# A change to a kernel

A Trainium2 kernel in raw Bass. Each change is traced through the code before it is run; then its result is given, and at the end why.

## The inputs

From the reference program:

~~~python
D_MODEL = 1024
BATCH = 1
SEQ = 256
DEPTH = 2
GRID_W = 64
CTX_LEN = 256
N_MIXERS = 2
N_HEADS = 16
HEAD_DIM = D_MODEL // N_HEADS
NA_KH = 8
NA_KW = 16
NA_QCB = NA_KW
NA_KCB = 2 * NA_KW
WA_KV_HEADS = 4
WA_GROUPS = N_HEADS // WA_KV_HEADS
WA_WINDOW = 128
WA_BLOCK = 128
D_FF = 2816
FFN_RES = 0.5
ROPE_BASE = 10000.0
N_MOD = 9
ALPHA = (2 * DEPTH) ** 0.25
BETA = (8 * DEPTH) ** -0.25
LN_EPS = 1e-5
NEG_INF = -1e30
N_NA_LAYERS = (DEPTH + 1) // 2
N_WA_LAYERS = DEPTH // 2
SGU_HEADS = 4
SGU_HEAD_DIM = 64
SGU_W = SGU_HEADS * SGU_HEAD_DIM
CHUNK = 128
FNET_GROUPS = 4
FNET_GROUP_DIM = 64
FNET_W = FNET_GROUPS * FNET_GROUP_DIM
MLA_HEADS = 4
QK_NOPE_DIM = 128
QK_ROPE_DIM = 64
QK_DIM = QK_NOPE_DIM + QK_ROPE_DIM
V_DIM = 128
Q_LORA = 256
KV_LORA = 128
MLA_W = MLA_HEADS * V_DIM
Q_BLOCK = 128
ROPE_THETA = 10000.0
OFF_U = 0
OFF_V = OFF_U + SGU_W
OFF_F = OFF_V + SGU_W
OFF_Q = OFF_F + FNET_W
OFF_KV = OFF_Q + Q_LORA
OFF_KR = OFF_KV + KV_LORA
N_EXPERTS = 16
EPS = 1e-6
def setup_inputs(seed=0):
    out = dict(first_inputs(seed))
    for name, value in second_inputs(seed + 1).items():
        if name != "x":
            out[name + "_2"] = value
    return out
def setup_inputs(seed=0):
    import zlib
    import numpy as np
    out = dict(_drawn_inputs(seed))
    spreads = {}
    factors = {'ctx': 3.528,
     'b_mod': 7.356,
     'na_rpb': 8.0,
     'wa_sinks': 8.0,
     'ctx_2': 3.392,
     'b_ada_2': 4.233,
     'sgu_norm_2': 8.0,
     'b_sgu_2': 8.0,
     'q_lora_norm_2': 8.0,
     'kv_lora_norm_2': 8.0,
     'q_norm_2': 8.0,
     'k_norm_2': 8.0}
    for name, (base, spread) in spreads.items():
        noise = np.random.default_rng([zlib.crc32(name.encode()), seed]).standard_normal(out[name].shape)
        drawn = base * np.exp(spread * noise) if base else spread * noise
        out[name] = __import__('jax').numpy.asarray(drawn.astype(out[name].dtype))
    for name, factor in factors.items():
        out[name] = (out[name] * factor).astype(out[name].dtype)
    return out
~~~

## The kernel

This version passes the check below. Parts that the changes do not touch are left out, as marked.

~~~python
from contextlib import ExitStack, contextmanager
import numpy as np
import concourse.bass as bass
from concourse import mybir
F32 = mybir.dt.float32
F32R = mybir.dt.float32r
ALU = mybir.AluOpType
ACT = mybir.ActivationFunctionType
AXX = mybir.AxisListType.X
ds = bass.ds
P = 128
D = 1024
KD = D // P
S = 256
C = 256
T = S + C
LAT, CTX = slice(0, S), slice(S, T)
GROUPS = (LAT, CTX)
DEPTH = 2
# ... lines 20 to 22 left out
GRID_W = 64
ROWS = S // GRID_W
HEADS = 16
HD = 64
NA_KH, NA_KW = 8, 16
RPB_PAD = 48
RPB_W = 2 * NA_KW - 1 + 2 * RPB_PAD
# ... lines 30 to 108 left out
class Counts:
    def __init__(self, sems, start=()):
        self.sems, self.n, self.var, self.last = sems, dict(start), {}, None
    def sem(self, key):
        return self.sems[key.split(":")[0]]
    def value(self, key, more=0):
        return self.n.get(key, 0) + self.var.get(key, 0) + more
    def next(self, key, k=1):
        self.n[key] = self.n.get(key, 0) + k
        return self.sem(key), self.value(key)
    def peek(self, key, more=0):
        return self.sem(key), self.value(key, more)
    def filled(self, b):
        return self.sems[f"bank_ready{b}"], self.value(f"bank_read{b}")
    def mark(self, key, k=1):
        self.last = self.next(key, k)
        return self.last[0], k
    @contextmanager
    def loop(self, eng, reps, strides):
# ... lines 128 to 131 left out
        before = dict(self.n)
        with eng.Fori(0, reps) as i:
            self.var = {key: i * k for key, k in strides.items()}
            yield i
            self.settle(eng)
        self.var = {}
        for key, n in self.n.items():
            grown = n - before.get(key, 0)
            assert grown == strides.get(key, 0), (key, grown)
            self.n[key] = before.get(key, 0) + grown * reps
    def settle(self, eng):
        if self.last is not None:
            eng.wait_ge(*self.last)
        self.last = None
SEMS = (
    [f"raw_full{r}" for r in range(RING)]
    + ["hi_ready", "split_ready", "units_done"]
    + [f"bank_ready{b}" for b in range(8)]
# ... lines 150 to 159 stand in the diff
FIRST_BLOCKS = 6
RIDERS = (12, 18, 12, 12)
def ffn_loops(blocks):
    yield "up", 0, 0, 1, None
    done = 0
    for half, (_, nf) in enumerate(HALVES):
        for kind, first, reps in (("up", 1 - half, nf // 2), ("down", 0, KD // 2)):
            take = min(blocks - done, reps - first)
            if take:
                yield kind, half, first, take, done
                done += take
            if reps - first > take:
                yield kind, half, first + take, reps - first - take, None
N_LOADS = DEPTH + 4 + 2 + 1 + 2 + 1 + 6 + 4
def build(nc, a, out):
# ... lines 175 to 189 left out
    xhi = new("xhi", [P, KD, T], F32R)
    xlo = new("xlo", [P, KD, T], F32R)
# ... lines 192 to 198 left out
    tmp = new("tmp", [P, 4, T])
# ... lines 200 to 202 left out
    eps_ln, eps_rms = small[:, 61:62], small[:, 62:63]
    sinks, nsinks = small[:, 8:24], small[:, 24:40]
    KB = 1024
# ... lines 206 to 222 left out
    px = at("px", [P, 10, T], F32, big)
    vtok = at("vtok", [P, 4, 2 * P], F32, big + 20 * KB)
    fd = at("fd", [P, 4, 4 * P], F32, big + 24 * KB)
    wsT = at("wsT", [P, 4, P], F32, big + 32 * KB)
    qn = at("qn", [P, 4, T], F32, big + 20 * KB)
    qr = at("qr", [P, 2, T], F32, big + 28 * KB)
    kn = at("kn", [P, 4, T], F32, big + 32 * KB)
    kr = at("kr", [P, 2, T], F32, big + 40 * KB)
    vt = at("vt", [P, 4, T], F32, big + 44 * KB)
    sq = at("sq", [P, 6, T], F32, big + 52 * KB)
# ... lines 233 to 254 left out
    def tab(name, *cols):
        at0, w = lay[name]
        return tables[:, at0:at0 + w] if not cols else tables[:, at0 + cols[0]:at0 + cols[1]]
    def v(name, i=0, n=None):
        tile, row, cnt = VEC[name]
        return vec[:, tile, row + i:row + i + (cnt - i if n is None else n)]
# ... lines 261 to 264 left out
    with ExitStack() as ctx:
        s = {name: ctx.enter_context(nc.semaphore(name)) for name in SEMS}
        bank = [ctx.enter_context(nc.psum_tensor(f"bank{b}", [P, T], F32)) for b in range(8)]
        block = ctx.enter_context(nc.Block())
        BANKS = {f"bank_read{b}": 1 for b in range(8)}
        def heads_pair_plan(wa, buf=0):
            items, pvs, outs = [], {}, {}
            group = 0
            for qq in range(2 if wa else 1):
                for e in range(2):
                    rows = slice(e * HD, (e + 1) * HD)
                    for g in range(1 if wa else 2):
                        for tt in range(2):
                            t = 2 * g + tt
                            items.append(dict(
                                nk=4 if g == 0 else 2, key0=0 if g == 0 else S,
                                ops=[(qS[rows, qq, t * P:(t + 1) * P], kS[rows, 0 if g == 0 else S:T])],
                                bias=(None if g else (tab("ident"), tab("wa_mask", tt * S, (tt + 1) * S)) if wa
# ... lines 283 to 301 left out
        def mla_plan(ctx_too):
            items, pvs, outs = [], {}, {}
            group = 0
            for hh in range(MLA_HEADS):
                rows = slice(hh % 2 * HD, hh % 2 * HD + HD)
# ... lines 307 to 326 left out
        def _(sp):
            n = Counts(s)
            unit_no = [0]
            def unit(src, width):
# ... lines 331 to 334 left out
                dst = raw[:, slot, 0:kt * cols].rearrange("p (k c) -> p k c", k=kt)
# ... lines 336 to 343 left out
            def up_down(w_in, w_out, blocks, w, first):
# ... lines 345 to 347 left out
                for kind, half, start, reps, m in ffn_loops(blocks):
                    f0, nf = HALVES[half]
                    with n.loop(sp, reps, dict(split_ready=4 if m is None else 8)) as i:
                        for q in range(4):
                            if m is not None:
                                unit(view[q][:, :, ds(i * 512 + (first + m) * 512, 512)], 1024)
                            if kind == "up":
                                f, part = q // 2, q % 2
                                unit(wi[:, :, ds(i * 256 + ((f0 + 2 * start + f) * P + part * FF), P)], 1024)
                            else:
                                d, part = q // 2, q % 2
# ... lines 359 to 370 left out
            for name in ("c", "c_ctx", "c_2", "c_ctx_2"):
                tile, row, cnt = VEC[name]
                src = a[name] if name in ("c_ctx", "c_ctx_2") else a[name][0]
# ... lines 374 to 438 left out
        def _(pe):
# ... lines 440 to 444 left out
            def acquire(b):
                pe.wait_ge(*n.next(f"bank_read{b}:free"))
            def evacuated(b):
                pe.wait_ge(*n.peek(f"bank_read{b}:free", 1))
# ... lines 449 to 519 left out
            def up_down(cols, blocks):
                before = input_tiles()
                for kind, half, start, reps, m in ffn_loops(blocks):
# ... lines 523 to 528 left out
                    with n.loop(pe, reps, loop):
# ... lines 530 to 534 left out
                        for q in range(4):
# ... lines 536 to 540 left out
                            else:
                                b, part = q // 2, q % 2
# ... lines 543 to 571 left out
            def attend(plan, where=BLOCK1, out_bank=7, started=None, coming=()):
                items, pvs, outs, out_cols = plan
                prob, pT, values, out_hi, out_lo = where
                def score(m):
# ... lines 576 to 586 left out
                    mm.then_inc(s[f"bank_ready{b}"], 1)
# ... lines 588 to 591 left out
                for m, it in enumerate(items):
# ... lines 593 to 600 left out
                    for pv in pvs.get(m, ()):
# ... lines 602 to 605 left out
                        rows, cols = pv["out"]
# ... lines 607 to 609 left out
                        if pv["done"]:
                            mm.then_inc(s[f"bank_ready{out_bank}"], 1)
# ... lines 612 to 621 left out
            mm.then_inc(s["bank_ready4"], 1)
            for k in range(KD):
# ... lines 624 to 627 left out
                mm.then_inc(s[f"bank_ready{b}"], 1)
            pe.wait_ge(*n.next("cond_ready"))
            for l in range(DEPTH):
                ctx_too = l < DEPTH - 1
# ... lines 632 to 652 left out
                else:
                    four = [(0, slice(0, T)), (1, slice(0, T)), (2, LAT), (3, LAT)]
                    def key_head(coming):
# ... lines 656 to 661 left out
                        for j, (b, x) in enumerate(((0, kS[:, LAT]), (2, qS[:, 0, LAT]), (3, qS[:, 1, LAT]))):
# ... lines 663 to 665 left out
                            pe.matmul(bank[rb][:, LAT], tab("rot"), x, start=True, stop=True).then_inc(s[f"bank_ready{rb}"], 1)
                        pe.wait_ge(*n.next("q_ready", 3))
                        pe.wait_ge(*n.peek("bank_read6:free", 1))
# ... lines 669 to 673 left out
                    loop = {"split_ready:use": 4, "bank_read0:free": 1, "bank_read1:free": 1, "bank_read2:free": 1,
                            "bank_read3:free": 1, "bank_read4:free": 4 + 2, "bank_read5:free": 4 + 1, "bank_read6:free": 8 + 1,
                            "bank_read7:free": 2, "p_ready": 8, "q_ready": 3}
# ... lines 677 to 680 left out
                layer_norm(cols)
                up_down(cols, RIDERS[2 * l + 1])
                layer_norm(cols)
            def small_product(b, pairs, o=slice(0, T), rows=slice(0, P), acq=True, ready=True):
                if acq:
                    acquire(b)
                for j, (lhs, rhs) in enumerate(pairs):
                    mm = pe.matmul(bank[b][rows, o], lhs, rhs, start=(j == 0), stop=(j == len(pairs) - 1), skip_group_check=True)
                if ready:
                    mm.then_inc(s[f"bank_ready{b}"], 1)
            def rms_stat(cols):
                acquire(5)
                for k in range(KD):
# ... lines 694 to 699 stand in the diff
                acquire(b)
                for t in range(2):
                    mm = pe.transpose(bank[b][:, t * P:(t + 1) * P], xtok[:, t, k * P:(k + 1) * P], tab("ident"))
                mm.then_inc(s[f"bank_ready{b}"], 1)
            for l in range(DEPTH):
                ctx_too = l < DEPTH - 1
# ... lines 706 to 735 stand in the diff
                    if tt == 0:
                        evacuated(5)
                    for i in range(2):
                        o = bank[b][:, i * S:(i + 1) * S]
# ... lines 740 to 764 stand in the diff
                    for e in range(2):
                        c0 = (2 * i + e) * QK_DIM + QK_NOPE
                        small_product(6 + i, [(wuq[:, k, c0:c0 + QK_ROPE], px[:, 6 + k, cols]) for k in range(2)], cols,
                                      slice(e * HD, (e + 1) * HD), e == 0, e == 1)
                for hh in range(4):
                    small_product(6 + hh % 2, [(wukv[:, hh * S:hh * S + P], px[:, 8, :])])
                for tt in range(4):
                    v_cols = wukv[:, :].rearrange("p (h c) -> p h c", c=S)[:, :, P:S]
                    small_product(6 + tt % 2, [(px[:, 8, tt * P:(tt + 1) * P], v_cols)])
# ... lines 774 to 784 stand in the diff
                attend(mla_plan(ctx_too), BLOCK2)
                for k in range(4):
                    pe.wait_ge(*n.next("x_ready"))
                evacuated(7)
                with n.loop(pe, 2, {"split_ready:use": 4, **{f"bank_read{b}:free": 1 for b in range(4)}}):
                    for b in range(4):
                        acquire(b)
                        product(b, unit(), KD, 0, xhi, xlo, cols, True, True)
                rms_stat(cols)
                pe.wait_ge(*n.next("moe_in_ready", KD))
                small_product(4, [(wr[:, k, :], hm[:, k, cols]) for k in range(KD)], cols, slice(0, N_EXP))
                for tt in tts:
                    for half in range(2):
                        b = 6 + half
                        acquire(b)
                        for j in range(4):
                            mm = pe.transpose(bank[b][:, j * P:(j + 1) * P], hm[:, half * 4 + j, tt * P:(tt + 1) * P], tab("ident"))
                        mm.then_inc(s[f"bank_ready{b}"], 1)
                    if tt == 0:
                        evacuated(4)
# ... lines 805 to 808 left out
                pe.wait_ge(*n.next("softmax_in"))
# ... lines 810 to 812 left out
                mm.then_inc(s["bank_ready4"], 1)
# ... lines 814 to 824 left out
                for g in range(len(tts) // 2):
                    for c2 in range(2):
# ... lines 827 to 832 left out
                        mm.then_inc(s[f"bank_ready{b}"], 1)
# ... lines 834 to 842 left out
                def turn():
# ... lines 844 to 848 left out
                    mm.then_inc(s["bank_ready4"], 1)
# ... lines 850 to 871 left out
                pe.wait_ge(*n.next("y_loaded", 16 * 2 * len(tts)))
                for k in range(KD):
# ... lines 874 to 879 left out
                    mm.then_inc(s[f"bank_ready{b}"], 1)
            pe.wait_ge(*n.next("h_ready", 7))
            for t in range(2):
                for half in range(2):
# ... lines 884 to 888 left out
                    mm.then_inc(s[f"bank_ready{b}"], 1)
        @block.scalar
        def _(act):
# ... lines 892 to 894 left out
            def own():
                if n.last is not None:
                    act.wait_ge(*n.last)
            def passed():
                act.sem_inc(s["act_passed"], 1)
            def split():
# ... lines 901 to 907 left out
                act.activation(whi[:, slot, :], raw[:, slot, :], ACT.Copy).then_inc(*n.mark("hi_ready"))
# ... lines 909 to 915 left out
            def condition(name):
                tile, row, cnt = VEC[name]
                src = vec[:, tile, row:row + 2 * KD].rearrange("p (g k) -> p k g", g=2)
                own()
                act.activation(cs[:, :, :], src, ACT.Silu).then_inc(*n.mark("cs_ready"))
# ... lines 921 to 965 left out
            def layer_norm(cols):
# ... lines 967 to 970 left out
                act.wait_ge(*n.filled(5))
                act.activation(tmp[:, 0, cols], bank[5][:, cols], ACT.Sqrt, bias=eps_ln).then_inc(*n.mark("bank_read5"))
# ... lines 973 to 979 left out
            def attend(plan, out_tile, where=BLOCK1, out_bank=7, after=lambda m: None):
                items, pvs, outs, out_cols = plan
                prob, pT, values, out_hi, out_lo = where
                def exp(m):
# ... lines 984 to 990 left out
                    if it["sink"]:
                        own()
                        passed()
                        act.activation(small[:, 4 + m % 2:5 + m % 2], sinks[:, ds(it["qhead"] + out_tile(0) * 2, 1)], ACT.Exp,
                                       bias=small[:, m % 2:m % 2 + 1]).then_inc(*n.mark("sink_exp"))
                exp(0)
                exp(1)
                for m, it in enumerate(items):
                    act.wait_ge(*n.filled(6))
                    src = bank[6][:, 0:it["nk"] * P].rearrange("p (k q) -> p k q", q=P)
                    act.activation(pT[:, it["pg"], 0:it["nk"], it["tt"] * P:(it["tt"] + 1) * P], src, ACT.Copy)\
                        .then_inc(*n.mark("bank_read6"))
# ... lines 1003 to 1005 left out
                    for qq in outs.get(m, ()):
                        act.wait_ge(*n.filled(out_bank))
# ... lines 1008 to 1024 left out
            for l in range(DEPTH):
                ctx_too = l < DEPTH - 1
# ... lines 1027 to 1036 left out
                if l == 0:
                    units(3)
                    for pair in range(KD):
                        more = pair < KD - 1
                        act.activation(qS[:, 0, :], bank[0][:, :], ACT.Copy, scale=HD ** -0.5).then_inc(*n.mark("bank_read0"))
                        n.next("bank_read1")
                        act.activation(vF[:, :], bank[2][:, :], ACT.Copy).then_inc(*n.mark("bank_read2"))
# ... lines 1044 to 1047 left out
                else:
                    def key_head(i, k):
                        act.activation(kS[:, :], bank[0][:, :], ACT.Copy).then_inc(*n.mark("bank_read0"))
                        act.activation(vF[:, :], bank[1][:, :], ACT.Copy).then_inc(*n.mark("bank_read1"))
# ... lines 1052 to 1072 left out
            def rms_stat(cols):
                act.wait_ge(*n.next("h_ready"))
                for k in range(KD):
                    act.activation(hm[:, k, cols], h[:, k, cols], ACT.Square).then_inc(*n.mark("squared"))
                act.wait_ge(*n.filled(5))
                act.activation(tmp[:, 0, cols], bank[5][:, cols], ACT.Sqrt, bias=eps_rms).then_inc(*n.mark("bank_read5"))
            def square(j, x, c):
                act.activation(sq[:, j, c], x, ACT.Square).then_inc(*n.mark("squared"))
            def root(b, j, c):
                act.wait_ge(*n.filled(b))
                act.activation(tmp[:, j, c], bank[b][:, c], ACT.Sqrt, bias=eps_rms).then_inc(*n.mark(f"bank_read{b}"))
            def copy(b, dst, src):
                act.wait_ge(*n.filled(b))
                act.activation(dst, src, ACT.Copy).then_inc(*n.mark(f"bank_read{b}"))
            n.next("h_ready", 7)
            for b in (4, 5):
                n.next(f"bank_read{b}", 4)
            for l in range(DEPTH):
                ctx_too = l < DEPTH - 1
                cols = slice(0, T) if ctx_too else LAT
                tts = range(4 if ctx_too else 2)
                rms_stat(slice(0, T))
                input_of(hm, None, lambda k, g: mcol(2 + l, 0, k, g), slice(0, T))
                for j in range(10):
                    units(1)
                    c = cols if j < 8 else slice(0, T)
                    act.activation(px[:, j, c], bank[j % 4][:, c], ACT.Gelu_apprx_tanh if j < 4 else ACT.Copy)\
                        .then_inc(*n.mark(f"bank_read{j % 4}"))
                own()
# ... lines 1102 to 1121 stand in the diff
                    copy(6 + i, qr[:, i, cols], bank[6 + i][:, cols])
                for b in (6, 7):
                    n.next(f"bank_read{b}", 4)
                own()
                for hh in range(4):
# ... lines 1127 to 1143 stand in the diff
                        units(1)
                        n.next(f"bank_read{b}")
                rms_stat(cols)
                input_of(hm, None, lambda k, g: mcol(2 + l, 3, k, g), cols, False)
                n.next("bank_read4")
                for tt in tts:
                    for b in (6, 7):
                        copy(b, htok[:, tt, (b - 6) * 512:(b - 5) * 512], bank[b][:, :])
                    if tt == 0:
                        n.next("bank_read5")
                act.wait_ge(*n.next("logits_moved"))
                nt = len(tts)
                act.activation(aff[:, 0:nt, :], aff[:, 0:nt, :], ACT.Exp).then_inc(*n.mark("softmax_exp"))
                for b in (4, 5):
                    n.next(f"bank_read{b}")
                for g in range(nt // 2):
                    for k in range(KD):
                        b = 4 + k % 4
                        if k % 2:
                            copy(b, xsT[:, k, :, g * CAP:(g + 1) * CAP], bank[b][:, :].rearrange("p (e s) -> p e s", s=CAP))
# ... lines 1164 to 1168 left out
                def tokens(e):
                    passed()
                    act.activation(est[:, :, 0:64].unsqueeze(2), xsT[:, :, ds(e, 1), :], ACT.Copy).then_inc(*n.mark("est_hi"))
                def hidden_high():
                    act.wait_ge(*n.filled(4))
# ... lines 1174 to 1176 left out
                def gate(turned):
                    units(4)
                    act.activation(tmp[0:64, 0, :], bank[0][64:P, :], ACT.Copy).then_inc(*n.mark("gate_low"))
                    n.next("bank_read0")
                    act.wait_ge(*n.next("gate_in"))
                    act.activation(tmp[0:64, 1, :], tmp[0:64, 1, :], ACT.Silu).then_inc(*n.mark("gate_ready"))
                    if turned:
                        hidden_high()
                def up():
                    units(4)
                    act.activation(tmp[0:64, 2, :], bank[1][64:P, :], ACT.Copy).then_inc(*n.mark("up_low"))
                    n.next("bank_read1")
                def down():
                    units(4)
                    act.wait_ge(*n.next("y_free"))
                    for half in range(2):
                        act.activation(ysb[0:64, half * 512:(half + 1) * 512], bank[2 + half][64:P, :], ACT.Copy).then_inc(*n.mark("y_low"))
# ... lines 1194 to 1219 left out
        def _(dve):
# ... lines 1221 to 1223 left out
            dve.sem_inc(s["split_ready"], RING)
            def own():
                if n.last is not None:
                    dve.wait_ge(*n.last)
# ... lines 1228 to 1248 left out
            def mod_columns(b, m, j):
                dve.wait_ge(*n.filled(b))
# ... lines 1251 to 1260 left out
            def finish_mods(m, first, blocks, bias, plus_one=(), halved=()):
# ... lines 1262 to 1264 left out
                dve.tensor_tensor(x, x, b.unsqueeze(2).broadcast_to([P, 4 * blocks, 2]), ALU.add).then_inc(*n.mark("dve"))
# ... lines 1266 to 1270 left out
            def low(k):
                dve.wait_ge(*n.next("xhi_ready"))
                dve.tensor_tensor(xlo[:, k, :], hm[:, k, :], xhi[:, k, :].bitcast(F32), ALU.subtract).then_inc(*n.mark("x_ready"))
# ... lines 1274 to 1332 left out
                            dve.tensor_tensor(lo, x, hi.bitcast(F32), ALU.subtract).then_inc(*n.mark("hidden_ready"))
# ... lines 1334 to 1336 left out
                dve.sem_inc(*n.mark("h_ready"))
            def layer_norm(cols, l, j, then=None, finish=None):
# ... lines 1339 to 1341 left out
                dve.tensor_copy(tmp[:, 1, cols], bank[4][:, cols]).then_inc(*n.mark("bank_read4"))
# ... lines 1343 to 1348 left out
                if then:
                    m, shift, scale = then
                    bias = v("ln_b", i, KD).unsqueeze(2).broadcast_to([P, KD, 2])
# ... lines 1352 to 1383 left out
            def attend(plan, out_tile, where=BLOCK1, out_bank=7, started=None, after=lambda m: None):
# ... lines 1385 to 1397 left out
                def normalise(m):
# ... lines 1399 to 1406 left out
                    dve.reciprocal(total, total).then_inc(*n.mark("dve"))
                    own()
                    x = prob[:, m % 2, 0:it["nk"] * P]
                    dve.tensor_scalar(x, x, total, None, ALU.mult).then_inc(*n.mark("p_ready"))
# ... lines 1411 to 1426 left out
            def rotate(b, x):
                dve.wait_ge(*n.filled(b))
                own()
                dve.tensor_tensor(tmp[:, 1, LAT], bank[b][:, LAT], tab("sin"), ALU.mult).then_inc(*n.mark(f"bank_read{b}"))
                own()
                dve.tensor_tensor(x, x, tab("cos"), ALU.mult).then_inc(*n.mark("dve"))
                own()
                dve.tensor_tensor(x, x, tmp[:, 1, LAT], ALU.add).then_inc(*n.mark("q_ready"))
            def out_projection(cols, m):
# ... lines 1436 to 1444 left out
                dve.sem_inc(*n.mark("h_ready"))
            dve.memset(cond[:, :, :].bitcast(F32), 0.0).then_inc(*n.mark("dve"))
            dve.memset(eps_ln, LN_EPS).then_inc(*n.mark("dve"))
            dve.memset(eps_rms, RMS_EPS).then_inc(*n.mark("dve"))
            dve.wait_ge(*n.filled(4))
            own()
            dve.tensor_copy(vec[:, :, :], bank[4][:, :].rearrange("p (j c) -> p j c", c=P)).then_inc(*n.mark("bank_read4"))
            own()
            dve.tensor_scalar(nsinks[:, :], sinks[:, :], -1.0, None, ALU.mult).then_inc(*n.mark("vec_ready"))
            for k in range(KD):
                b = 5 + k % 2
                dve.wait_ge(*n.filled(b))
# ... lines 1457 to 1462 left out
            for l in range(DEPTH):
                ctx_too = l < DEPTH - 1
# ... lines 1465 to 1476 left out
                if l == 0:
                    units(3)
                    for pair in range(KD):
# ... lines 1480 to 1483 left out
                        def values():
                            dve.wait_ge(*n.filled(6))
                            dve.tensor_copy(vS[:, :, :], bank[6][:, :].rearrange("p (t c) -> p t c", c=P)).then_inc(*n.mark("bank_read6"))
# ... lines 1487 to 1489 left out
                else:
                    def key_head(i, k):
                        for b in range(4):
                            n.next(f"bank_read{b}")
                        dve.wait_ge(*n.filled(6))
                        own()
                        dve.tensor_copy(vS[:, :, 0:HD], bank[6][:, :].rearrange("p (t c) -> p t c", c=P)[:, :, 0:HD])\
                            .then_inc(*n.mark("bank_read6"))
# ... lines 1498 to 1518 left out
            def rms_modulate(m, scale, cols, split_too):
                own()
                dve.sem_inc(*n.mark("h_ready"))
                groups = [(g, c) for g, c in enumerate(GROUPS) if c.start < cols.stop]
                dve.wait_ge(*n.next("bank_read5"))
                own()
                dve.reciprocal(tmp[:, 1, cols], tmp[:, 0, cols]).then_inc(*n.mark("dve"))
                own()
                def scaled(k):
                    for g, c in groups:
                        dve.scalar_tensor_tensor(hm[:, k, c], h[:, k, c], mcol(m, scale, k, g), tmp[:, 1, c], ALU.mult, ALU.mult)\
                            .then_inc(*n.mark("scaled" if (g, c) == groups[-1] else "dve"))
                if split_too:
                    scaled_and_low(scaled)
                else:
                    for k in range(KD):
                        scaled(k)
            def copy(b, dst, src, key=None):
                dve.wait_ge(*n.filled(b))
                own()
                dve.tensor_copy(dst, src).then_inc(*n.mark(key or f"bank_read{b}"))
# ... lines 1540 to 1549 stand in the diff
            own()
            dve.sem_inc(*n.mark("h_ready"))
            for k in range(KD):
                b = 4 + k % 2
                copy(b, h[:, k, CTX], bank[b][:, 0:S])
            for l in range(DEPTH):
                ctx_too = l < DEPTH - 1
                cols = slice(0, T) if ctx_too else LAT
                tts = range(4 if ctx_too else 2)
                nt = len(tts)
                rms_modulate(2 + l, 1, slice(0, T), True)
# ... lines 1561 to 1577 stand in the diff
                    for i in range(2):
# ... lines 1579 to 1619 stand in the diff
                more = 1 if ctx_too else 0
                with n.loop(dve, 2, strides(dve=4 * more, **{f"bank_read{b}": 1 for b in range(4)})) as i:
                    for b in range(4):
                        units(1)
                        residual(b, 2 + l, 2, i * 4 + b, cols)
                rms_modulate(2 + l, 4, cols, False)
                copy(4, tmp[0:N_EXP, 0, cols], bank[4][0:N_EXP, cols])
                copy(5, aff[:, 0:nt, :], bank[5][:, 0:nt * N_EXP].rearrange("p (t e) -> p t e", e=N_EXP))
                for b in (6, 7):
                    n.next(f"bank_read{b}", nt)
                A = aff[:, 0:nt, :]
                peak, total = pos[:, 0, 0:nt], pos[:, 1, 0:nt]
                own()
                dve.tensor_reduce(peak, A, AXX, ALU.max).then_inc(*n.mark("dve"))
                own()
                dve.tensor_tensor(A, A, peak.unsqueeze(2).broadcast_to([P, nt, N_EXP]), ALU.subtract).then_inc(*n.mark("logits_moved"))
                dve.wait_ge(*n.next("softmax_exp"))
                dve.tensor_reduce(total, A, AXX, ALU.add).then_inc(*n.mark("dve"))
                own()
                dve.reciprocal(total, total).then_inc(*n.mark("dve"))
                own()
                dve.tensor_tensor(A, A, total.unsqueeze(2).broadcast_to([P, nt, N_EXP]), ALU.mult).then_inc(*n.mark("softmax_in"))
                copy(4, tmp[0:N_EXP, 1, cols], bank[4][0:N_EXP, cols])
                for g in range(nt // 2):
# ... lines 1644 to 1656 left out
                    dve.tensor_tensor(place, place, taken, ALU.mult).then_inc(*n.mark("dve"))
# ... lines 1658 to 1660 left out
                for tt in tts:
                    own()
                    dve.tensor_tensor(oh[:, tt, :, :], pos[:, tt, :].unsqueeze(2).broadcast_to([P, N_EXP, CAP]),
                                      tab("slots").unsqueeze(1).broadcast_to([P, N_EXP, CAP]), ALU.is_equal).then_inc(*n.mark("dve"))
# ... lines 1665 to 1681 left out
                dve.sem_inc(*n.mark("slots_used"))
# ... lines 1683 to 1686 left out
                def hidden_low():
                    dve.wait_ge(*n.next("hidT_hi"))
                    dve.tensor_tensor(hidT[:, :, 64:P], bank[4][:, 0:256].rearrange("p (j c) -> p j c", c=64),
                                      hidT[:, :, 0:64].bitcast(F32), ALU.subtract).then_inc(*n.mark("bank_read4"))
                def gate(turned):
# ... lines 1692 to 1694 left out
                    dve.tensor_tensor(tmp[0:64, 1, :], bank[0][0:64, :], tmp[0:64, 0, :], ALU.add).then_inc(*n.mark("bank_read0"))
                    own()
                    dve.sem_inc(*n.mark("gate_in"))
                    if turned:
                        hidden_low()
                def up():
                    units(4)
                    dve.wait_ge(*n.next("up_low"))
                    dve.tensor_tensor(tmp[0:64, 2, :], bank[1][0:64, :], tmp[0:64, 2, :], ALU.add).then_inc(*n.mark("bank_read1"))
                    dve.wait_ge(*n.next("gate_ready"))
                    own()
                    dve.tensor_tensor(hid[0:64, :], tmp[0:64, 1, :], tmp[0:64, 2, :], ALU.mult).then_inc(*n.mark("hid_ready"))
                def down():
# ... lines 1708 to 1713 left out
                    dve.sem_inc(*n.mark("slots_used"))
# ... lines 1715 to 1732 left out
                for k in range(KD):
                    b = 4 + k % 4
                    dve.wait_ge(*n.filled(b))
                    residual(b, 2 + l, 5, k, cols)
                own()
                dve.sem_inc(*n.mark("h_ready"))
            for t in range(2):
                for half in range(2):
                    b = 4 + half
                    dve.wait_ge(*n.filled(b))
# ... lines 1743 to 1745 left out
            dve.sem_inc(*n.mark("out_ready"))
        @block.gpsimd
        def _(pool):
# ... lines 1749 to 1751 left out
            pool.wait_ge(*n.next("x_ready", 2 * KD))
            n.next("bank_read7", RIDERS[0])
            rpb = a["rpb"]
            with n.loop(pool, 2, dict(bank_read7=4, bias_loaded=8 * 64, bias_ready=8)) as i:
                for f in range(4):
                    pool.wait_ge(*n.peek("bank_read7", -1))
                    for e in range(2):
                        for t in range(2):
                            for r2 in range(2):
# ... lines 1761 to 1763 left out
                                rows = rpb[ds(head, 1), row0:row0 + ROWS, 0:GRID_W]
                                src = bass.AP(rpb.tensor, rows.offset, [[1, GRID_W], [RPB_W, ROWS], [1, GRID_W]])
# ... lines 1766 to 1816 left out
~~~

## The check

Each version is built for the chip and then run in the instruction-level simulator with its race detector on. The run must end, and the outputs must be finite and agree with the reference within bounds. A version can fail by a data race, a semaphore race, a deadlock, NaN or inf, wrong values, a read of memory that it has not written, or a refusal by the build. The simulator fills memory that was never written with NaN and refuses most reads of bytes that still belong to an earlier tile.

## Change 1, to the kernel above

~~~diff
--- before.py
+++ after.py
@@ -150,10 +150,10 @@
     + [f"bank_read{b}" for b in range(8)]
     + ["act", "dve", "pe_passed", "act_passed",
        "zeroed", "inputs_loaded", "vec_ready", "cs_ready", "cond_ready", "mod_ready",
-       "out_ready", "hm_ready", "scaled", "xhi_ready", "x_ready", "hidden_ready", "h_ready",
+       "out_ready", "hm_ready", "scaled", "inverse_ready", "xhi_ready", "x_ready", "hidden_ready", "h_ready",
        "centered", "squared", "max_ready", "p_ready", "ao_hi", "stored",
        "bias_loaded", "bias_ready", "sink_ready", "sink_exp",
-       "small_loaded", "ctx_loaded", "moe_in_ready", "norm_ready", "q_ready", "ya_ready", "logits_moved", "softmax_in", "softmax_exp",
+       "small_loaded", "ctx_loaded", "moe_in_ready", "q_ready", "ya_ready", "logits_moved", "softmax_in", "softmax_exp",
        "slots_ready", "slots_used", "est_hi", "est_ready", "gate_low", "gate_in", "gate_ready", "up_low", "hid_ready", "hidT_hi",
        "y_low", "y_stored", "y_free", "y_loaded"]
 )
@@ -694,6 +694,8 @@
                     pe.wait_ge(*n.next("squared"))
                     mm = pe.matmul(bank[5][:, cols], tab("mean_d"), hm[:, k, cols], start=(k == 0), stop=(k == KD - 1))
                 mm.then_inc(s["bank_ready5"], 1)
+            def row_of(part):
+                return tab("ident")[:, 32 * part:32 * part + 1].broadcast_to([P, P])
             pe.wait_ge(*n.next("ctx_loaded", 16))
             for k in range(KD):
                 b = 4 + k % 2
@@ -706,30 +708,51 @@
                 cols = slice(0, T) if ctx_too else LAT
                 tts = range(4 if ctx_too else 2)
                 rms_stat(slice(0, T))
+                def fourier(i):
+                    b = 4 + i
+                    for g in range(len(tts) // 2):
+                        for part in range(2):
+                            for t in range(2):
+                                mm = pe.matmul(bank[b][:, g * S:(g + 1) * S], fd[:, 2 * g + t, i * S + part * P:i * S + (part + 1) * P],
+                                               tab("dft_n", (2 * part + t) * S, (2 * part + t + 1) * S),
+                                               start=(part + t == 0), stop=(part + t == 2), skip_group_check=True)
+                    mm.then_inc(s[f"bank_ready{b}"], 1)
                 first_products(range(3), cols, input_tiles())
                 for j in range(3, 10):
                     acquire(j % 4)
                     product(j % 4, unit(), KD, 0, xhi, xlo, cols if j < 8 else slice(0, T), True, True)
                 pe.wait_ge(*n.next("small_loaded", 5 * 16))
-                for b, tiles, m in ((4, 2, "mean_256"), (5, 2, "mean_256"), (6, 1, "mean_128")):
-                    c = slice(0, T) if b == 6 else cols
-                    acquire(b)
+                acquire(4)
+                for part, (tiles, m) in enumerate(((2, "mean_256"), (2, "mean_256"), (1, "mean_128"))):
+                    c = slice(0, T) if part == 2 else cols
                     for j in range(tiles):
                         pe.wait_ge(*n.next("squared"))
-                        mm = pe.matmul(bank[b][:, c], tab(m), sq[:, 2 * (b - 4) + j, c], start=(j == 0), stop=(j == tiles - 1))
-                    mm.then_inc(s[f"bank_ready{b}"], 1)
+                        mm = pe.matmul(bank[4][32 * part:32 * part + 32, c], tab(m)[:, 0:32], sq[:, 2 * part + j, c],
+                                       start=(j == 0), stop=(j == tiles - 1), skip_group_check=True)
+                mm.then_inc(s["bank_ready4"], 1)
                 acquire(7)
                 for hh in range(4):
                     mm = pe.transpose(bank[7][:, hh * P:(hh + 1) * P], wsgu[:, hh, :], tab("ident"))
                 mm.then_inc(s["bank_ready7"], 1)
-                pe.wait_ge(*n.next("norm_ready", 5))
+                for tt in tts:
+                    b = 6 + tt % 2
+                    acquire(b)
+                    for i in range(2):
+                        mm = pe.matmul(bank[b][:, i * S:(i + 1) * S], px[:, 4 + i, tt * P:(tt + 1) * P], tab("dft_d"),
+                                       start=True, stop=True, skip_group_check=True)
+                    mm.then_inc(s[f"bank_ready{b}"], 1)
+                pe.wait_ge(*n.next("inverse_ready"))
+                for part in range(3):
+                    small_product(5 + part, [(row_of(part)[0:96, :], tmp[0:96, 0, slice(0, T) if part == 2 else cols])],
+                                  slice(0, T) if part == 2 else cols)
+                acquire(4)
+                fourier(0)
                 for tt in tts:
                     b = 4 + tt % 2
                     acquire(b)
                     for i in range(2):
                         mm = pe.transpose(bank[b][:, i * P:(i + 1) * P], px[:, 2 + i, tt * P:(tt + 1) * P], tab("ident"))
                     mm.then_inc(s[f"bank_ready{b}"], 1)
-                evacuated(7)
                 for tt in tts:
                     b = 4 + tt % 2
                     acquire(b)
@@ -740,25 +763,8 @@
                         pe.matmul(o, vtok[:, tt, i * P:(i + 1) * P], wsT[:, 2 * i:2 * i + 2, :], start=True, stop=False, skip_group_check=True)
                         mm = pe.matmul(o, tab("ones")[0:1, :], bsgu[0:1, i * S:(i + 1) * S], start=False, stop=True, skip_group_check=True)
                     mm.then_inc(s[f"bank_ready{b}"], 1)
-                for tt in tts:
-                    b = 6 + tt % 2
-                    acquire(b)
-                    for i in range(2):
-                        mm = pe.matmul(bank[b][:, i * S:(i + 1) * S], px[:, 4 + i, tt * P:(tt + 1) * P], tab("dft_d"),
-                                       start=True, stop=True, skip_group_check=True)
-                    mm.then_inc(s[f"bank_ready{b}"], 1)
-                evacuated(6)
-                evacuated(7)
-                for i in range(2):
-                    b = 4 + i
-                    acquire(b)
-                    for g in range(len(tts) // 2):
-                        for part in range(2):
-                            for t in range(2):
-                                mm = pe.matmul(bank[b][:, g * S:(g + 1) * S], fd[:, 2 * g + t, i * S + part * P:i * S + (part + 1) * P],
-                                               tab("dft_n", (2 * part + t) * S, (2 * part + t + 1) * S),
-                                               start=(part + t == 0), stop=(part + t == 2), skip_group_check=True)
-                    mm.then_inc(s[f"bank_ready{b}"], 1)
+                acquire(5)
+                fourier(1)
                 for hh in range(4):
                     small_product(6 + hh % 2, [(wuq[:, k, hh * QK_DIM:hh * QK_DIM + P], px[:, 6 + k, cols]) for k in range(2)], cols)
                 for i in range(2):
@@ -774,11 +780,19 @@
                 for side in range(2):
                     c = slice(0, T) if side else cols
                     pe.wait_ge(*n.next("squared", 5 if side else 6))
+                    acquire(4 + side)
                     for hh in range(4):
                         r = sq[:, 4, c] if side else sq[:, 4 + hh // 2, c]
                         m = "half0" if side else f"half{hh % 2}"
-                        small_product(4 + hh, [(tab("mean_192"), sq[:, hh, c]), (tab(m), r)], c)
-                pe.wait_ge(*n.next("norm_ready", 8 + 8))
+                        small_product(4 + side, [(tab("mean_192")[:, 0:32], sq[:, hh, c]), (tab(m)[:, 0:32], r)], c,
+                                      slice(32 * hh, 32 * hh + 32), False, hh == 3)
+                for side in range(2):
+                    c = slice(0, T) if side else cols
+                    pe.wait_ge(*n.next("inverse_ready"))
+                    for hh in range(4):
+                        small_product(4 + hh, [(row_of(hh), tmp[:, side, c])], c)
+                for j in range(4):
+                    evacuated(4 + j)
                 for j, x in enumerate((qr[:, 0, LAT], qr[:, 1, LAT], kr[:, 0, LAT], kr[:, 1, LAT])):
                     small_product(4 + j, [(tab("rot"), x)], LAT)
                 pe.wait_ge(*n.next("q_ready", 4))
@@ -1102,20 +1116,28 @@
                 for j, t in enumerate((2, 3, 6, 7, 8)):
                     c = cols if t < 8 else slice(0, T)
                     square(j, px[:, t, c], c)
-                for j in range(3):
-                    root(4 + j, j, slice(0, T) if j == 2 else cols)
+                act.wait_ge(*n.filled(4))
+                if ctx_too:
+                    act.activation(tmp[0:96, 0, :], bank[4][0:96, :], ACT.Sqrt, bias=eps_rms[0:96, :]).then_inc(*n.mark("bank_read4"))
+                else:
+                    act.activation(tmp[64:96, 0, CTX], bank[4][64:96, CTX], ACT.Sqrt, bias=eps_rms[64:96, :]).then_inc(*n.mark("act"))
+                    act.activation(tmp[0:96, 0, LAT], bank[4][0:96, LAT], ACT.Sqrt, bias=eps_rms[0:96, :]).then_inc(*n.mark("bank_read4"))
                 n.next("bank_read7")
                 for tt in tts:
+                    copy(6 + tt % 2, fd[:, tt, :], bank[6 + tt % 2][:, :])
+                for b in (5, 6, 7):
+                    n.next(f"bank_read{b}")
+                act.wait_ge(*n.filled(4))
+                act.activation(xhi[:, 2, cols], bank[4][:, cols], ACT.Copy).then_inc(*n.mark("xhi_ready"))
+                n.next("bank_read4")
+                for tt in tts:
                     n.next(f"bank_read{4 + tt % 2}", 2)
-                for tt in tts:
-                    copy(6 + tt % 2, fd[:, tt, :], bank[6 + tt % 2][:, :])
+                act.wait_ge(*n.filled(5))
+                act.activation(xhi[:, 3, cols], bank[5][:, cols], ACT.Copy).then_inc(*n.mark("xhi_ready"))
+                n.next("bank_read5")
                 act.wait_ge(*n.next("ya_ready"))
                 for i in range(2):
                     act.activation(xhi[:, i, cols], px[:, i, cols], ACT.Copy).then_inc(*n.mark("xhi_ready"))
-                for i in range(2):
-                    act.wait_ge(*n.filled(4 + i))
-                    act.activation(xhi[:, 2 + i, cols], bank[4 + i][:, cols], ACT.Copy).then_inc(*n.mark("xhi_ready"))
-                    n.next(f"bank_read{4 + i}")
                 for hh in range(4):
                     copy(6 + hh % 2, qn[:, hh, cols], bank[6 + hh % 2][:, cols])
                 for i in range(2):
@@ -1127,17 +1149,15 @@
                     square(hh, qn[:, hh, cols], cols)
                 for i in range(2):
                     square(4 + i, qr[:, i, cols], cols)
-                for hh in range(4):
-                    root(4 + hh, hh, cols)
-                act.wait_ge(*n.next("norm_ready", 5 + 8))
+                root(4, 0, cols)
+                for b in (6, 7):
+                    act.wait_ge(*n.peek(f"bank_read{b}"))
                 for hh in range(4):
                     square(hh, kn[:, hh, :], slice(0, T))
                 square(4, px[:, 9, :], slice(0, T))
-                for hh in range(4):
-                    root(4 + hh, hh, slice(0, T))
-                n.next("norm_ready", 8)
+                root(5, 1, slice(0, T))
                 for b in range(4, 8):
-                    n.next(f"bank_read{b}")
+                    n.next(f"bank_read{b}", 3)
                 attend(mla_plan(ctx_too), lambda hh: 4 + hh, BLOCK2)
                 with n.loop(act, 2, strides(**{f"bank_read{b}": 1 for b in range(4)})):
                     for b in range(4):
@@ -1540,10 +1560,7 @@
             def inverse(b, j, c):
                 dve.wait_ge(*n.next(f"bank_read{b}"))
                 own()
-                dve.reciprocal(tmp[:, j, c], tmp[:, j, c]).then_inc(*n.mark("dve"))
-            def normed(dst, src, weight, root, key="norm_ready"):
-                own()
-                dve.scalar_tensor_tensor(dst, src, weight, root, ALU.mult, ALU.mult).then_inc(*n.mark(key))
+                dve.reciprocal(tmp[:, j, c], tmp[:, j, c]).then_inc(*n.mark("inverse_ready"))
             for name in ("qn", "qr"):
                 own()
                 dve.tensor_scalar(v(name), v(name), QK_DIM ** -0.5, None, ALU.mult).then_inc(*n.mark("dve"))
@@ -1561,17 +1578,35 @@
                 for j in range(10):
                     units(1)
                     n.next(f"bank_read{j % 4}")
-                for j in range(3):
-                    inverse(4 + j, j, slice(0, T) if j == 2 else cols)
+                copy(7, wsT[:, :, :], bank[7][:, :].rearrange("p (h c) -> p h c", c=P))
+                dve.wait_ge(*n.next("bank_read4"))
+                own()
+                if ctx_too:
+                    dve.reciprocal(tmp[0:96, 0, :], tmp[0:96, 0, :]).then_inc(*n.mark("inverse_ready"))
+                else:
+                    dve.reciprocal(tmp[64:96, 0, CTX], tmp[64:96, 0, CTX]).then_inc(*n.mark("dve"))
+                    dve.reciprocal(tmp[0:96, 0, LAT], tmp[0:96, 0, LAT]).then_inc(*n.mark("inverse_ready"))
+                for tt in tts:
+                    n.next(f"bank_read{6 + tt % 2}")
+                dve.wait_ge(*n.filled(5))
+                own()
                 for i in range(2):
-                    normed(px[:, 2 + i, cols], px[:, 2 + i, cols], v("sgu", 2 * l + i, 1), tmp[:, 0, cols])
-                for i in range(2):
-                    normed(px[:, 6 + i, cols], px[:, 6 + i, cols], v("qlora", 2 * l + i, 1), tmp[:, 1, cols])
-                normed(px[:, 8, :], px[:, 8, :], v("kvlora", l, 1), tmp[:, 2, :])
-                copy(7, wsT[:, :, :], bank[7][:, :].rearrange("p (h c) -> p h c", c=P))
+                    x = px[:, 2 + i, cols]
+                    dve.scalar_tensor_tensor(x, x, v("sgu", 2 * l + i, 1), bank[5][:, cols], ALU.mult, ALU.mult)\
+                        .then_inc(*n.mark("bank_read5" if i else "dve"))
+                dve.wait_ge(*n.next("xhi_ready"))
+                dve.tensor_tensor(xlo[:, 2, cols], bank[4][:, cols], xhi[:, 2, cols].bitcast(F32), ALU.subtract).then_inc(*n.mark("bank_read4"))
                 for tt in tts:
                     b = 4 + tt % 2
                     copy(b, vtok[:, tt, :], bank[b][:, 0:2 * P])
+                dve.wait_ge(*n.filled(6))
+                for i in range(2):
+                    x = px[:, 6 + i, cols]
+                    dve.scalar_tensor_tensor(x, x, v("qlora", 2 * l + i, 1), bank[6][:, cols], ALU.mult, ALU.mult)\
+                        .then_inc(*n.mark("bank_read6" if i else "dve"))
+                dve.wait_ge(*n.filled(7))
+                dve.scalar_tensor_tensor(px[:, 8, :], px[:, 8, :], v("kvlora", l, 1), bank[7][:, :], ALU.mult, ALU.mult)\
+                    .then_inc(*n.mark("bank_read7"))
                 for tt in tts:
                     b = 4 + tt % 2
                     dve.wait_ge(*n.filled(b))
@@ -1579,41 +1614,42 @@
                         for e in range(2):
                             rows = slice(e * HD, (e + 1) * HD)
                             x = px[rows, i, tt * P:(tt + 1) * P]
-                            own()
                             dve.tensor_tensor(x, x, bank[b][rows, i * S + e * P:i * S + (e + 1) * P], ALU.mult)\
                                 .then_inc(*n.mark(f"bank_read{b}" if i + e == 2 else "dve"))
                 own()
                 dve.sem_inc(*n.mark("ya_ready"))
-                for tt in tts:
-                    n.next(f"bank_read{6 + tt % 2}")
+                dve.wait_ge(*n.next("xhi_ready"))
+                dve.tensor_tensor(xlo[:, 3, cols], bank[5][:, cols], xhi[:, 3, cols].bitcast(F32), ALU.subtract).then_inc(*n.mark("bank_read5"))
+                own()
+                dve.sem_inc(*n.mark("x_ready", 2))
                 for i in range(2):
                     dve.wait_ge(*n.next("xhi_ready"))
                     dve.tensor_tensor(xlo[:, i, cols], px[:, i, cols], xhi[:, i, cols].bitcast(F32), ALU.subtract).then_inc(*n.mark("x_ready"))
-                for i in range(2):
-                    dve.wait_ge(*n.next("xhi_ready"))
-                    dve.tensor_tensor(xlo[:, 2 + i, cols], bank[4 + i][:, cols], xhi[:, 2 + i, cols].bitcast(F32), ALU.subtract)\
-                        .then_inc(*n.mark(f"bank_read{4 + i}"))
-                    own()
-                    dve.sem_inc(*n.mark("x_ready"))
                 n.next("bank_read6", 3)
                 n.next("bank_read7", 3)
                 for hh in range(4):
                     copy(6 + hh % 2, kn[:, hh, :], bank[6 + hh % 2][:, :])
                 for tt in range(4):
                     copy(6 + tt % 2, vt[:, tt, :], bank[6 + tt % 2][:, :])
-                for hh in range(4):
-                    inverse(4 + hh, hh, cols)
+                inverse(4, 0, cols)
+                inverse(5, 1, slice(0, T))
+                own()
                 for hh in range(4):
                     rows = slice(hh % 2 * HD, hh % 2 * HD + HD)
-                    normed(qn[:, hh, cols], qn[:, hh, cols], v("qn", l, 1), tmp[:, hh, cols])
+                    b = bank[4 + hh]
+                    dve.wait_ge(*n.filled(4 + hh))
+                    x = qn[:, hh, cols]
+                    dve.scalar_tensor_tensor(x, x, v("qn", l, 1), b[:, cols], ALU.mult, ALU.mult).then_inc(*n.mark("dve"))
                     x = qr[rows, hh // 2, cols]
-                    normed(x, x, v("qr", l, 1)[rows, :], tmp[rows, hh, cols])
-                for hh in range(4):
-                    inverse(4 + hh, hh, slice(0, T))
+                    dve.scalar_tensor_tensor(x, x, v("qr", l, 1)[rows, :], b[rows, cols], ALU.mult, ALU.mult).then_inc(*n.mark(f"bank_read{4 + hh}"))
                 for hh in range(4):
                     rows = slice(hh % 2 * HD, hh % 2 * HD + HD)
-                    normed(kn[:, hh, :], kn[:, hh, :], v("kn", l, 1), tmp[:, hh, :])
-                    normed(kr[rows, hh // 2, :], px[rows, 9, :], v("kr", l, 1)[rows, :], tmp[rows, hh, :])
+                    b = bank[4 + hh]
+                    dve.wait_ge(*n.filled(4 + hh))
+                    x = kn[:, hh, :]
+                    dve.scalar_tensor_tensor(x, x, v("kn", l, 1), b[:, :], ALU.mult, ALU.mult).then_inc(*n.mark("dve"))
+                    dve.scalar_tensor_tensor(kr[rows, hh // 2, :], px[rows, 9, :], v("kr", l, 1)[rows, :], b[rows, :], ALU.mult, ALU.mult)\
+                        .then_inc(*n.mark(f"bank_read{4 + hh}"))
                 for j, x in enumerate((qr[:, 0, LAT], qr[:, 1, LAT], kr[:, 0, LAT], kr[:, 1, LAT])):
                     rotate(4 + j, x)
                 attend(mla_plan(ctx_too), lambda hh: 4 + hh, BLOCK2)
~~~

### Trace

1. Hunks in order.
 - `SEMS`: `inverse_ready` in, `norm_ready` out.
 - PE helper: `row_of(part)`, a stride-0 view of one `ident` column.
 - PE, first part: three statistics go to 32-row strips of bank 4. The DFT moves earlier (banks 6/7). `row_of` products go to banks 5/6/7. `fourier(0)` (bank 4) runs before the transposes and `fourier(1)` (bank 5) after the SGU products.
 - PE, MLA: statistics go to four strips of banks 4 and 5, then `row_of` products, then four `evacuated`.
 - ACT: one or two Sqrt on `tmp[0:96,0]`, early `fd` copies, new `xhi` order. MLA keeps two roots.
 - DVE: one reciprocal. The norm multiplies read PSUM, and `wsT`, `xlo` and `x_ready` are reordered.

2. Counter convention. `filled` waits for `bank_ready` to reach the reader's count, `acquire` takes the next count, and `evacuated` peeks one more. This fits one read increment per fill. The initial values are in left-out lines.

3. Bank 4, first part, layer 0 (four token tiles).
 - PE fills: statistics, `fourier(0)`, transposes tt=0,2, SGU tt=0,2. That makes 6.
 - ACT: Sqrt mark 1, `n.next("bank_read4")` 1, then `n.next(..., 2)` for tt=0,2, giving 4. Sum 6.
 - DVE: next 1, `xlo` mark 1, two copies, two SGU marks. Sum 6.
 - With two tiles in layer 1 each side has 4. The counts agree.

4. Bank 5.
 - PE: row 0, two transposes, two SGU, `fourier(1)`, so 6.
 - ACT: 1 from `for b in (5, 6, 7)`, 4, then 1 after `xhi[:, 3]`.
 - DVE: stt, 2, 2, `xlo` 3. Equal, and ACT's `filled(5)` comes after 5 counted reads, so it meets the sixth fill.

5. Banks 6 and 7. Bank 6: DFT two, row 1. ACT copies two and nexts one; DVE nexts two and marks one. Bank 7 has `wsT` first: ACT does `n.next("bank_read7")` before its copies, and DVE does `copy(7, wsT...)` before its nexts. Equal.

6. Are the strips legal, and do they erase each other? `bank[4][32 * part:32 * part + 32, c]` gives M=32 at partitions 0, 32, 64, and 96 in MLA. The Trainium skill (PSUM page) puts the zero region at bank × 32-partition quadrants, so a `start` in one strip leaves the other strips' bits alone. The ready increment sits on the last matmul, and the tensor engine page says matmuls complete in program order.

7. Does `row_of` give the right value? lhsT[k,m] = ident[k,32*part], so out[m,n] = tmp[32*part,n]. The old lhsT matrices served all 128 output rows with one statistic, so their columns are alike and 32 columns suffice. For K=96, rows 0..95 are read. In layer 1, part 2 reads all T columns, while only `tmp[64:96, 0, CTX]` is rewritten in CTX. Is `tmp[0:64, 0, CTX]` unwritten? `rms_stat(slice(0, T))` wrote `tmp[:, 0, cols]` over all T at the top of the layer, so it is finite and multiplied by 0. Closed.

8. Layer 1 has two Sqrt; the first marks `act`, the second `bank_read4`, and DVE waits only the latter. The PSUM page calls the ScalarE/VectorE queues strict FIFO, and an engine-attached increment fires on completion. The two writes are disjoint, and the later mark stands behind the earlier. The `scaled` helper relies on the same thing by marking its first group `dve`.

9. Removed waits.
 - `evacuated(7)` for `wsT`: `acquire(7)` for DFT tt=1 now waits for that copy, before the SGU products.
 - `evacuated(6)`/`evacuated(7)` for `fd`: the `row_of` products acquire 6 and 7, waiting for the last two `fd` copies (tt=2,3, or 0,1 in layer 1). `fourier(0)` follows them.
 - `norm_ready` 5: transposes of `px[:, 2 + i]` follow `acquire(4)`, met by the `xlo[:, 2]` mark, which DVE issues after both `px` multiplies. `wuq` hh=0 acquires bank 6, met by the second `px[:, 6 + i]` multiply. `wukv` reads `px[:, 8]` after hh=1 acquired bank 7, met by that multiply.
 - vtok: `acquire(4)` and `evacuated(5)` cover both banks.

10. Early writes and aliases. `fd` is 24..32 KB, `vtok` 20..24, `wsT` 32..34, `px` 0..20, `sq` 52..64, so all are disjoint. `qn` and `qr` cover 20..32 and are written after the `wuq` products, which PE issues after `fourier(1)` and the SGU products. `kn` over `wsT` likewise. `xhi[:, 2]` is overwritten after `filled(4)` of `fourier(0)`, behind all ten products that read it.

11. Could the order lock up? ACT: Sqrt, `fd` copies, `filled(4)`, xhi 2, `filled(5)` (`fourier(1)`), xhi 3, `ya_ready`. DVE: `wsT`, reciprocal, bank 5 multiplies, xhi 2, vtok, px 6/7/8, SGU multiplies, `ya_ready`, xhi 3. PE needs from DVE only `wsT`, inverse, bank 5, xlo 2, vtok, SGU before `fourier(1)`. ACT's `filled(5)` needs nothing after itself. No cycle. The `xhi_ready` order 2, 3, 0, 1 matches on both sides; `x_ready` totals 2+1+1 = 4, which PE waits.

12. SGU multiplies drop `own()`. Each of the four touches its own rows and tile of `px[.., i, ..]` and none reads another's result. `ya_ready` follows an `own()`.

13. MLA counts. Bank 4 PE: statistics, row side 0, row side 1, rot = 4. ACT: root 1 + 3. DVE: inverse's next 1, two multiplies, rotate = 4. Bank 5 is the same. Banks 6/7: 3, 3, 3. `inverse_ready`: one in the first part, two here, and PE waits three.

14. Does ACT square `kn` before it exists? `act.wait_ge(*n.peek(f"bank_read{b}"))` comes after the `n.next(..., 4)`, which counts two `wukv` and two `vt` reads per bank, so the DVE `kn` copies have landed. Is `sq` overwritten while PE reads side 0? `root(4, 0, cols)` first waits for bank 4's fill, the end of side 0. PE waits `squared` 6, then 5; ACT gives 6, then 5.

15. MLA `tmp`. DVE writes `kn` after `inverse(5, 1, ...)`, which waits for ACT's root behind its squares. PE reads `tmp[:, side]` with all 128 rows written, as four strips fill 128. `rotate` writes `tmp[:, 1, LAT]` only after the rot fill, behind all row products. `evacuated(4 + j)` covers the last `qn`, `kn`, `qr` and `kr` writes before rot and `attend`.

16. Operand rules. Each DVE norm multiply has one PSUM tensor, one SBUF tensor and a pointer scalar, with matching `rows`. The vector page limits apply to two PSUM inputs or two SBUF inputs in different quadrants, and neither occurs. Whether the builder objects to a stride-0 fp32 stationary operand, the Trainium skill does not say; the access pattern is an ordinary step of 0.

17. Weighing: no fault was found. The riskiest new access is PE's read of `px[:, 2 + i]` in the transposes without `norm_ready`; `acquire(4)`, met by the `xlo[:, 2, cols]` mark behind the multiplies, closes it. The remaining doubt is the stride-0 weights and any left-out use of `norm_ready`. Forecast: the version passes.

Verdict before the run: it passes the check (chance of passing: 86 in 100).

### Result

The version passed the check.

## Why change 1 passed

A near version deadlocked:

~~~text
DeadlockException: Deadlock detected!
simulate(): machine quiescent with 18 timeline(s) still parked — deadlock:
  core 0 I-12308: parked on SemWait { wait: SyncWait { sync_type: semaphore, id: 111, ant_name: Some("bank_ready4"), wait_mode: sem_ge_imm, wait_value: Some(75), wait_reg: None }, receive_overhead_ns: 8 }
  core 0 I-17589: parked on SemWait { wait: SyncWait { sync_type: semaphore, id: 137, ant_name: Some("xhi_ready"), wait_mode: sem_ge_imm, wait_value: Some(57), wait_reg: None }, receive_overhead_ns: 7 }
[cut]
~~~

From that version to this one:

~~~diff
--- before.py
+++ after.py
@@ -154,5 +154,5 @@
        "centered", "squared", "max_ready", "p_ready", "ao_hi", "stored",
        "bias_loaded", "bias_ready", "sink_ready", "sink_exp",
-       "small_loaded", "ctx_loaded", "moe_in_ready", "norm_ready", "q_ready", "ya_ready", "logits_moved", "softmax_in", "softmax_exp",
+       "small_loaded", "ctx_loaded", "moe_in_ready", "q_ready", "ya_ready", "logits_moved", "softmax_in", "softmax_exp",
        "slots_ready", "slots_used", "est_hi", "est_ready", "gate_low", "gate_in", "gate_ready", "up_low", "hid_ready", "hidT_hi",
        "y_low", "y_stored", "y_free", "y_loaded"]
@@ -746,6 +746,4 @@
                     small_product(5 + part, [(row_of(part)[0:96, :], tmp[0:96, 0, slice(0, T) if part == 2 else cols])],
                                   slice(0, T) if part == 2 else cols)
-                evacuated(6)
-                evacuated(7)
                 acquire(4)
                 fourier(0)
@@ -1564,7 +1562,4 @@
                 own()
                 dve.reciprocal(tmp[:, j, c], tmp[:, j, c]).then_inc(*n.mark("inverse_ready"))
-            def normed(dst, src, weight, root, key="norm_ready"):
-                own()
-                dve.scalar_tensor_tensor(dst, src, weight, root, ALU.mult, ALU.mult).then_inc(*n.mark(key))
             for name in ("qn", "qr"):
                 own()
~~~

The tightest place is the new chain among PE, ACT and DVE around `fourier(0)`. DVE reads the bank 6 and 7 row products only after `xlo[:, 2, cols]`, and that subtraction stands behind `dve.wait_ge(*n.next("xhi_ready"))`. ACT marks that `xhi_ready` only after `filled(4)`, which `fourier(0)` supplies. PE must therefore issue `fourier(0)` without waiting for DVE to read those row products. Here it goes from the row products straight to `acquire(4)`, which the statistics Sqrt satisfies.

The near version had `evacuated(6)` and `evacuated(7)` just before that `acquire(4)`. `evacuated` peeks one read further, so PE waited for DVE's `px[:, 6 + i]` multiplies. The result is a ring: PE waits for DVE, DVE for ACT, ACT for PE. The message fits: I-12308 is parked on `bank_ready4` at 75 (likely ACT's `filled(4)`), and I-17589 on `xhi_ready` at 57 (likely DVE before `xlo[:, 2, cols]`). The PE entry is not among the printed lines.

The removed waits were not needed for `fd`. The row products' own `acquire(6)` and `acquire(7)` already wait for its last copies. The rule is in the code: `acquire` covers earlier fills, `evacuated` the latest one too. The `norm_ready` removals are inert.

The trace in hindsight. The forecast was right. Step 11 decided it: the queue orders it lists contain no cycle, with PE needing from DVE only work ahead of `fourier(1)`. Step 9 supplied the other half, that the row products' acquires cover the `fd` copies. No step's conclusion is false, but some details are. Step 1 gives DVE one reciprocal in the first part, where layer 1 has two. Step 16 credits the limit on two PSUM inputs to the vector page, but it stands on the PSUM page. Step 2 rested on left-out initial counts, and step 7 on matrix columns inferred alike from left-out tables. Step 8 took completion order from a strict FIFO queue, which is more than the PSUM page states outright. The pass settles, for build and simulator, the stride-0 stationary operand and the feared left-out use of `norm_ready`. It settles neither the step 8 ordering nor anything else on a chip.

To carry over. When products are moved ahead of others across engines, trace what the reader of each bank waits for before it reads. A wait for the latest fill's read closes a ring if that read stands behind a product the waiting engine has yet to issue.
